# A change to a kernel

A Trainium2 kernel in Tile. Each change is traced through the code before it is run; then its result is given, and at the end why.

## The inputs

From the reference program:

~~~python
D_MODEL = 1024
BATCH = 1
SEQ = 256
DEPTH = 2
CTX_LEN = 256
GRID_W = 64
HEAD_DIM = 64
ROPE_BASE = 10000.0
BLOCK = 128
A_HEADS = 8
A_KV = 2
WINDOW = 128
B_HEADS = 8
B_KV = 2
LRU_WIDTH = D_MODEL
LRU_BLOCKS = 16
LRU_BLOCK_DIM = LRU_WIDTH // LRU_BLOCKS
CONV_W = 4
LRU_C = 8.0
D_FF = 4 * D_MODEL
N_BRANCH = 3
ALPHA = (2 * DEPTH) ** 0.25
BETA = (8 * DEPTH) ** -0.25
LN_EPS = 1e-5
RMS_EPS = 1e-6
NEG_INF = -1e30
IN_COLS = (A_HEADS + 2 * A_KV + B_HEADS + 2 * B_KV) * HEAD_DIM + 2 * LRU_WIDTH + N_BRANCH * D_MODEL
kernel_name = "hybrid_parallel_gated_dit_block"
_drawn_inputs = setup_inputs
def setup_inputs(seed: int = 0) -> dict:
    key = jax.random.key(seed)
    ks = jax.random.split(key, 32)
    f32 = jnp.float32
    L = DEPTH
    bd = LRU_BLOCK_DIM
    def nrm(k, shape, scale):
        return jax.random.normal(k, shape, f32) * scale
    u = jax.random.uniform(ks[17], (L, 2, LRU_WIDTH), f32, 0.9, 0.999)
    p = u ** (1.0 / LRU_C)
    c_lam = jnp.log(p) - jnp.log1p(-p)
    return {
        "x": nrm(ks[0], (BATCH, SEQ, D_MODEL), 1.0),
        "c": nrm(ks[1], (BATCH, D_MODEL), 1.0),
        "ctx": nrm(ks[2], (BATCH, CTX_LEN, D_MODEL), 1.0),
        "c_ctx": nrm(ks[3], (D_MODEL,), 1.0),
        "w_ada": nrm(ks[4], (L, D_MODEL, 6 * D_MODEL), D_MODEL ** -0.5),
        "b_ada": nrm(ks[5], (L, 6 * D_MODEL), 0.02),
        "w_in": nrm(ks[6], (L, D_MODEL, IN_COLS), D_MODEL ** -0.5),
        "a_sink": nrm(ks[7], (L, A_HEADS), 0.5),
        "b_q_gain": 1.0 + nrm(ks[8], (L, HEAD_DIM), 0.02),
        "b_k_gain": 1.0 + nrm(ks[9], (L, HEAD_DIM), 0.02),
        "c_conv_w": nrm(ks[10], (L, CONV_W, LRU_WIDTH), CONV_W ** -0.5),
        "c_conv_b": nrm(ks[11], (L, LRU_WIDTH), 0.02),
        "c_wr": nrm(ks[12], (L, 2, LRU_BLOCKS, bd, bd), bd ** -0.5),
        "c_br": nrm(ks[13], (L, 2, LRU_WIDTH), 0.02),
        "c_wi": nrm(ks[14], (L, 2, LRU_BLOCKS, bd, bd), bd ** -0.5),
        "c_bi": nrm(ks[15], (L, 2, LRU_WIDTH), 0.02),
        "c_lam": c_lam,
        "w_br_a": nrm(ks[18], (L, A_HEADS * HEAD_DIM, D_MODEL), BETA * (A_HEADS * HEAD_DIM) ** -0.5),
        "w_br_b": nrm(ks[19], (L, B_HEADS * HEAD_DIM, D_MODEL), BETA * (B_HEADS * HEAD_DIM) ** -0.5),
        "w_br_c": nrm(ks[20], (L, LRU_WIDTH, D_MODEL), BETA * LRU_WIDTH ** -0.5),
        "w_out": nrm(ks[21], (L, D_MODEL, D_MODEL), BETA * D_MODEL ** -0.5),
        "ln1_g": 1.0 + nrm(ks[22], (L, D_MODEL), 0.02),
        "ln1_b": nrm(ks[23], (L, D_MODEL), 0.02),
        "w_ff1": nrm(ks[24], (L, D_MODEL, D_FF), D_MODEL ** -0.5),
        "w_ff2": nrm(ks[25], (L, D_FF, D_MODEL), BETA * D_FF ** -0.5),
        "ln2_g": 1.0 + nrm(ks[26], (L, D_MODEL), 0.02),
        "ln2_b": nrm(ks[27], (L, D_MODEL), 0.02),
    }
def setup_inputs(seed=0):
    import zlib
    import numpy as np
    out = dict(_drawn_inputs(seed))
    spreads = {}
    factors = {'a_sink': 179.496,
     'b_q_gain': 30.032,
     'b_k_gain': 29.766,
     'c_conv_b': 3.864,
     'c_br': 51.4,
     'c_bi': 25.645}
    for name, (base, spread) in spreads.items():
        noise = np.random.default_rng([zlib.crc32(name.encode()), seed]).standard_normal(out[name].shape)
        drawn = base * np.exp(spread * noise) if base else spread * noise
        out[name] = __import__('jax').numpy.asarray(drawn.astype(out[name].dtype))
    for name, factor in factors.items():
        out[name] = (out[name] * factor).astype(out[name].dtype)
    return out
~~~

## The kernel

This version passes the check below. Parts that the changes do not touch are left out, as marked.

~~~python
from collections import deque
from contextlib import ExitStack
import concourse.bass as bass
import concourse.tile as tile
from concourse import mybir
from concourse._compat import with_exitstack
F32 = mybir.dt.float32
F32R = mybir.dt.float32r
AF = mybir.ActivationFunctionType
ALU = mybir.AluOpType
AX = mybir.AxisListType
D = 1024
KD = D // 128
SEQ = 256
T = 2 * SEQ
DEPTH = 2
HD = 64
FF = 4 * D
ALPHA = (2 * DEPTH) ** 0.25
LN_EPS = 1e-5
RMS_EPS = 1e-6
CTX, LAT = slice(0, SEQ), slice(SEQ, T)
BOTH = slice(0, T)
COL = dict(qA=0, kvA=512, qB=768, kvB=1280, xr=1536, yr=2560, g=3584)
VEC = {}
_VECS = [("c_conv_w", 64), ("c_conv_b", 16), ("c_br", 32), ("c_bi", 32), ("c_lam", 32),
         ("ln1_g", 16), ("ln1_b", 16), ("ln2_g", 16), ("ln2_b", 16), ("b_ada", 96)]
for _n, _k in _VECS:
    VEC[_n] = sum(VEC[n][1] for n in VEC), _k
NVEC = sum(k for _, k in _VECS)
class Kern:
    def __init__(self, tc, es, a):
        self.tc, self.nc, self.a = tc, tc.nc, a
        ec = es.enter_context
        self.pc = ec(tc.tile_pool(name="const", bufs=1))
        self.pl = ec(tc.tile_pool(name="layer", bufs=2))
        self.pg = ec(tc.tile_pool(name="gen", bufs=63))
        self.pw = ec(tc.tile_pool(name="w", bufs=4))
        self.pr = ec(tc.tile_pool(name="raw", bufs=3))
        self.pst = ec(tc.tile_pool(name="stats", bufs=4))
        self.psm = ec(tc.tile_pool(name="small", bufs=24))
        self.pp = ec(tc.tile_pool(name="psum", bufs=8, space=bass.MemoryType.PSUM))
        self.pd = ec(tc.tile_pool(name="dram", bufs=1, space=bass.MemoryType.DRAM))
        self.pe = 0.0
        self.flags = set()
        self.bg = deque()
        self.bg_next = 0.0
        self.hi_act = True
        self.tables = []
    def g(self, name, dt=F32, shape=(128, T)):
        return self.pg.tile(list(shape), dt, tag="g", name=name)
    def ps(self, name):
        return self.pp.tile([128, 512], F32, tag="ps", name=name)
    def sm(self, name, n):
        return self.psm.tile([128, n], F32, tag="sm", name=name)
    def mm(self, out, lhsT, rhs, start, stop, cost=None, **kw):
        n = rhs.free_size()
        self.pe += cost if cost is not None else max(n * 0.42, 107)
        self.nc.tensor.matmul(out, lhsT, rhs, start=start, stop=stop, **kw)
    def tp(self, out, in_):
        if in_.dtype != F32:
            in_ = in_.bitcast(F32)
        self.pe += 107
        n = in_.shape[0]
        self.nc.tensor.transpose(out, in_, self.ident if n == 128 else self.ident[0:n, 0:n])
    def act(self, out, in_, func, **kw):
        ins = self.nc.scalar.activation(out, in_, func, **kw).ins
        table = self.tables[-1][0] if self.tables else None
        if func != table and not (func == AF.Tanh and table in (AF.Exp, AF.Sigmoid, AF.Gelu_apprx_tanh)):
            self.tables.append((AF.Exp if func == AF.Tanh else func, []))
        self.tables[-1][1].append(ins)
    def order_tables(self):
        dep = mybir.DependencyInfo(mybir.DependencyClass.NoSync, mybir.DependencyReason.DATA)
        for (_, before), (_, after) in zip(self.tables, self.tables[1:]):
            for i in after:
                for j in before:
                    self.tc.add_manual_dep(i, j.name, dep)
    def copy(self, eng, out, in_):
        if eng == "a":
            self.nc.scalar.copy(out, in_)
        elif eng == "v":
            self.nc.vector.tensor_copy(out, in_)
        else:
            self.nc.gpsimd.tensor_copy(out, in_)
    def split(self, hi, lo, src, eng="a"):
        self.copy(eng, hi, src)
        self.nc.vector.tensor_tensor(lo, src, hi.bitcast(F32), op=ALU.subtract)
    def v(self, name, i):
        c = VEC[name][0] + i
        return self.vt[:, c:c + 1]
# ... lines 91 to 96 stand in the diff
            return w[r0:r0 + 128 * k, c0:c0 + 256].rearrange("(k p) c -> p k c", p=128)
        for l in range(DEPTH):
            win = a["w_in"][l]
            order = ("xr0 yr0 xr1 yr1 xr2 yr2 xr3 yr3 kvA kvB qA0 qA1 qB0 qB1",
                     "xr0 xr1 yr0 yr1 kvA xr2 yr2 kvB xr3 yr3 qA0 qA1 qB0 qB1")[l]
# ... lines 102 to 113 stand in the diff
            f2 = lambda q: [((l, "f2", q, n), cols(a["w_ff2"][l], 256 * n, 1024 * q), KD) for n in range(4)]
            U += f1(0) + f1(1) + f2(0) + f1(2) + f2(1) + f1(3) + f2(2) + f2(3)
        self.units = U
        self.u_dma = self.u_split = 0
        self.u_cur = -1
        self.raw, self.wt = {}, {}
        self.pieces = deque()
    def emit_dma(self, upto):
        while self.u_dma <= min(upto, len(self.units) - 1):
            i = self.u_dma
            _, src, k = self.units[i]
            raw = self.pr.tile([128, KD, 256], F32, tag="raw", name="raw")
            self.nc.sync.dma_start(out=raw[:, 0:k, :], in_=src)
            self.raw[i] = raw
            self.u_dma += 1
    def queue_split(self, i):
        if i >= len(self.units) or i < self.u_split:
            return
        assert i == self.u_split
        self.u_split += 1
        k = self.units[i][2]
        whi = self.pw.tile([128, KD, 256], F32R, tag="w", name="whi")
        wlo = self.pw.tile([128, KD, 256], F32R, tag="w", name="wlo")
        self.wt[i] = (whi, wlo)
        raw = self.raw.pop(i)
        for p in range(0, k, 2):
            def piece(p=p):
                self.split(whi[:, p:p + 2, :], wlo[:, p:p + 2, :], raw[:, p:p + 2, :],
                           "a" if self.hi_act else "v")
            self.pieces.append(piece)
    def flush_pieces(self):
        while self.pieces:
# ... lines 146 to 166 left out
    def tick(self):
# ... lines 168 to 170 left out
        if self.bg and self.pe >= self.bg_next:
            self.bg_step()
    def bg_step(self):
        cost, f, _ = self.bg.popleft()
        f()
        self.bg_next = self.pe + cost
    def drain_bg(self):
        while self.bg:
            self.bg.popleft()[1]()
    def ada_queue(self, l, blocks, extra=False):
        nb, st = len(blocks), {}
        rows_of = slice(0, 32 * nb)
        ks = 4 // nb
        def dma(i):
            pool, tag = (self.pw, "w") if extra and i == KD // ks - 1 else (self.pr, "raw")
            raw = pool.tile([128, ks, nb, 512], F32, tag=tag, name="raw_ada")
            src = self.a["w_ada"][l, 128 * ks * i:128 * ks * (i + 1), :].rearrange("(k p) c -> p k c", p=128)
            if nb == 4:
                self.nc.sync.dma_start(out=raw[:, 0].rearrange("p b c -> p (b c)"),
                                       in_=src[:, 0, 512 * blocks[0]:512 * blocks[0] + 2048])
            else:
                for j, b in enumerate(blocks):
                    self.nc.sync.dma_start(out=raw[:, :, j, :], in_=src[:, :, 512 * b:512 * b + 512])
            st[i] = raw
            if ks * (i + 1) == KD:
                st["b"] = self.g("b_ada")
                for j in range(nb):
                    b = 512 * blocks[j]
                    self.nc.sync.dma_start(out=st["b"][32 * j:32 * j + 32, :],
                                           in_=self.a["b_ada"][l, b:b + 512].partition_broadcast(32))
        def mms(i):
            if i == 0:
                st["ps"] = self.ps("ps_ada")
            raw = st.pop(i)
            for k in range(ks):
                kk = ks * i + k
                for j in range(nb):
                    self.mm(st["ps"][32 * j:32 * j + 32, :], self.silu[:, kk, :], raw[:, k, j, :],
                            kk == 0, kk == KD - 1, tile_position=(0, 32 * j))
            if ks * (i + 1) == KD:
                rows = self.g("ada_rows")
                self.nc.vector.tensor_tensor(rows[rows_of], st["ps"][rows_of], st["b"][rows_of], op=ALU.add)
                self.gate_rows(l, blocks, rows)
                self.ada_fin = lambda: self.ada_finish(l, blocks, rows)
        for i in range(KD // ks):
            self.ada_q.append((lambda i=i: dma(i), lambda i=i: mms(i)))
# ... lines 217 to 226 left out
    def ada_finish(self, l, blocks, rows):
# ... lines 228 to 235 left out
        for j, b in enumerate(blocks):
# ... lines 237 to 248 left out
        for b in blocks:
            what, hf = b // 2, b % 2
            if what in (1, 4):
                which = 0 if what == 1 else 1
# ... lines 253 to 263 left out
    def gate_rows(self, l, blocks, rows):
        gates = [(j, b) for j, b in enumerate(blocks) if b // 2 in (2, 5)]
# ... lines 266 to 273 left out
    def row(self, name, src):
        ts = []
        for hf in range(2):
            t = self.g(name)
            self.nc.sync.dma_start(out=t, in_=src[512 * hf:512 * hf + 512].partition_broadcast(128))
            ts.append(t)
# ... lines 280 to 282 left out
    def setup(self):
# ... lines 284 to 288 left out
        self.silu = pc.tile([128, KD, 32], F32, name="silu")
# ... lines 290 to 307 left out
        self.xd = self.pd.tile([SEQ, D], F32, name="xd")
        self.gd = self.pd.tile([DEPTH, 2, 2, D], F32, name="gd")
        self.ycd = self.pd.tile([KD, 128, T], F32, name="ycd")
# ... lines 311 to 318 left out
        vv = nc.vector
        vv.tensor_scalar(ab, lam, -1.0, None, op0=ALU.mult)
        vv.tensor_tensor(ab, ab, lam, op=ALU.max)
        self.act(e, ab, AF.Exp, scale=-1.0)
        vv.tensor_scalar(s, e, 2.0, None, op0=ALU.add)
        vv.reciprocal(s, s)
        vv.tensor_tensor(y, e, s, op=ALU.mult)
        vv.tensor_tensor(y2, y, y, op=ALU.mult)
        vv.memset(s, 1.0 / 19)
        for n in range(17, 0, -2):
            vv.tensor_tensor(s, s, y2, op=ALU.mult)
            vv.tensor_scalar(s, s, 1.0 / n, None, op0=ALU.add)
        vv.tensor_tensor(s, s, y, op=ALU.mult)
        vv.tensor_scalar(ab, lam, -1.0, 0.0, op0=ALU.mult, op1=ALU.max)
        vv.scalar_tensor_tensor(s, s, 2.0, ab, op0=ALU.mult, op1=ALU.add)
        vv.tensor_scalar(self.sp, s, 8.0, None, op0=ALU.mult)
        vv.tensor_scalar(self.spn, s, -8.0, None, op0=ALU.mult)
    def layer_consts(self, l):
# ... lines 337 to 343 left out
        for n in "qk":
            gt = row[:, 8 + HD * "qk".index(n):8 + HD * "qk".index(n) + HD]
# ... lines 346 to 355 left out
    def cm(self, w, xs, cols, b, k=KD, name="ps_cm"):
        whi, wlo = w
        n = cols.stop - cols.start
# ... lines 359 to 361 left out
        for i in range(k):
            xhi, xlo = xs[i]
            self.mm(o, whi[:, i, bs], xhi[:, cols], i == 0, False)
            self.mm(o, whi[:, i, bs], xlo[:, cols], False, False)
            self.mm(o, wlo[:, i, bs], xhi[:, cols], False, i == k - 1)
            self.tick()
            yield
        self.out = o
    def cm_now(self, *args, **kw):
        for _ in self.cm(*args, **kw):
            pass
        return self.out
    def first_ada(self, q):
        nc, c0 = self.nc, 256 * q
        for k in (2 * q, 2 * q + 1):
            t = self.g("xT")
            nc.sync.dma_start(out=t, in_=self.a["v_tokens"][128 * k:128 * k + 128, :])
            self.x.append(t)
        src = self.a["w_ada"][0, :, 0:2 * D].rearrange("r (j c) -> r j c", j=2)
        ws = []
        for k in range(KD):
            t = self.g("w_ada", shape=(128, 2, 256))
            nc.sync.dma_start(out=t, in_=src[128 * k:128 * k + 128, :, c0:c0 + 256])
            ws.append(t)
        return ws
    def first_mod(self, q, ws):
        p = self.ps("ps_ada")
        for k in range(KD):
            for j in range(2):
                self.mm(p[32 * j:32 * j + 32, 0:256], self.silu[:, k, :], ws[k][:, j, :], k == 0, k == KD - 1,
# ... lines 392 to 395 left out
    def first_h(self, q, rows):
# ... lines 397 to 406 left out
        for i in range(2):
# ... lines 408 to 411 left out
            hi, lo = self.g("h_hi", F32R), self.g("h_lo", F32R)
            self.split(hi, lo, h, "v")
            self.h.append((hi, lo))
        self.pin.append(last)
    def start(self):
# ... lines 417 to 421 left out
        ws.append(self.first_ada(3))
        self.lw = {c: self.lru_weights(0, c) for c in range(2)}
        rows = self.first_mod(0, ws[0])
        for q in range(4):
# ... lines 426 to 430 left out
            for k in range(2):
                for g in self.first[:4 if q < 2 else 2]:
                    if 2 * q + k < KD - 1:
# ... lines 434 to 438 left out
    def lru_weights(self, l, c):
        nc = self.nc
        raw = self.g("gw_raw", shape=(128, 4, 128))
        nc.sync.dma_start(out=raw, in_=self.a["v_gate"][l, c])
        hi, lo = self.gw[c % 2]
        nc.gpsimd.tensor_copy(hi, raw)
        nc.gpsimd.tensor_tensor(lo, raw, hi.bitcast(F32), op=ALU.subtract)
        return hi, lo
    def conv(self, l, c, p, cols):
# ... lines 448 to 451 left out
        xc, hi, lo = (t[:, cols] for t in self.xc[c])
        r3 = p.rearrange("p (s t) -> p s t", t=SEQ)
        x3 = xc.rearrange("p (s t) -> p s t", t=SEQ)
        nc.scalar.activation(xc, p, AF.Identity, scale=w(1), bias=self.v("c_conv_b", 8 * l + c))
        for j, d in ((0, -1), (2, 1), (3, 2)):
            lo_, n = max(0, -d), SEQ - abs(d)
            o = x3[:, :, lo_:lo_ + n]
            nc.vector.scalar_tensor_tensor(o, r3[:, :, lo_ + d:lo_ + d + n], w(j), o, op0=ALU.mult, op1=ALU.add)
        self.split(hi, lo, xc, "v")
    def gates(self, l, c):
        nc = self.nc
        whi, wlo = self.lw.pop(c)
        xc, hi, lo = self.xc[c]
        for d in range(2):
            ps = []
            for j in range(2):
                p = self.ps("ps_gate")
                i = 2 * d + j
                self.mm(p, whi[:, i, :], hi, True, False)
                self.mm(p, whi[:, i, :], lo, False, False)
                self.mm(p, wlo[:, i, :], hi, False, True)
                ps.append(p)
# ... lines 474 to 479 left out
    def lru_rest(self, l, batch, cols):
        nc, bg = self.nc, self.bg
# ... lines 482 to 484 left out
        for k in cd:
# ... lines 486 to 492 left out
            bg.append((self.LRU_PACE[l], f, True))
        for k in cd:
            def f(k=k):
# ... lines 496 to 500 left out
                st[k].append(q)
            bg.append((self.LRU_PACE[l], f, True))
        for k in cd:
# ... lines 504 to 506 left out
            bg.append((self.LRU_PACE[l], f, True))
# ... lines 508 to 513 left out
        bg.append((4 * self.LRU_PACE[l], f, True))
        for c in batch:
            for d in range(2):
# ... lines 517 to 524 left out
                bg.append((self.LRU_PACE[l], f, True))
            def f(c=c):
                hf, hb = st.pop((c, 0))[3], st.pop((c, 1))[3]
                yr = self.yr.pop(c)
                nc.vector.tensor_tensor(hf[:, cols], hf[:, cols], hb[:, cols], op=ALU.add)
                nc.vector.tensor_tensor(hf[:, cols], hf[:, cols], yr[:, cols], op=ALU.mult)
                st[c] = hf
                self.xc.pop(c)
            bg.append((self.LRU_PACE[l], f, True))
        for c in batch:
            bg.append((100, lambda c=c: nc.sync.dma_start(out=self.ycd[c][:, cols], in_=st.pop(c)[:, cols]), True))
    def lru(self, l):
        nc = self.nc
        cols = BOTH if l == 0 else LAT
# ... lines 539 to 546 left out
        def yr_blocks(b):
# ... lines 548 to 550 left out
            for i in range(2):
# ... lines 552 to 554 left out
                else:
                    p = self.cm_now(w, self.h, cols, i)
                self.yr[2 * b + i] = p
        def finish(b):
            rest = deque()
            for step in self.bg:
                if step[2]:
                    step[1]()
                else:
                    rest.append(step)
            self.bg = rest
            for c in (2 * b, 2 * b + 1):
                y = self.g("yr")
                self.act(y[:, cols], self.yr[c], AF.Gelu_apprx_tanh)
# ... lines 569 to 571 left out
            self.lru_rest(l, (2 * b, 2 * b + 1), cols)
# ... lines 573 to 616 left out
    def tm(self, w, tbs, evac, xs=None):
        xs = xs or self.h
        whi, wlo = w
        for tb in tbs:
# ... lines 621 to 623 left out
            for i in range(KD):
# ... lines 625 to 627 left out
                self.mm(o, hlo[:, ts], whi[:, i, :], False, i == KD - 1)
                self.tick()
                yield
            evac(tb, o)
    def post(self, x, nh, t, tabs, rs, stack):
        nc = self.nc
        x3 = x.rearrange("p (n d) -> p n d", d=HD)
        def norm():
            if rs is not None:
                nc.gpsimd.tensor_tensor(x3, x3, rs()[:, :, None].to_broadcast([128, nh, HD]), op=ALU.mult)
                if t is None:
                    nc.gpsimd.tensor_tensor(x3, x3, tabs[2][:, None, :].to_broadcast([128, nh, HD]), op=ALU.mult)
        def rope():
# ... lines 641 to 651 left out
            nc.vector.tensor_tensor(x3, x3, c[:, None, :].to_broadcast([128, nh, HD]), op=ALU.mult)
            nc.vector.tensor_tensor(x3, x3, u, op=ALU.add)
        return [(300 if rs is not None else 0, norm, False), (1000 if t is not None else 0, rope, False),
                (500, stack, False)]
    def queue_stages(self, lists):
        for st in zip(*lists):
            self.bg.extend(st)
    def rms_scale(self, ss, n):
        nc = self.nc
        self.act(ss[:, 0:n], ss[:, 0:n], AF.Sqrt, scale=1.0 / HD, bias=self.eps_rms)
        nc.vector.reciprocal(ss[:, 0:n], ss[:, 0:n])
    def sumsq(self, x, nh, out):
        nc = self.nc
        sq = self.g("sq", shape=(128, nh, HD))
        nc.gpsimd.tensor_tensor(sq, x.rearrange("p (n d) -> p n d", d=HD), x.rearrange("p (n d) -> p n d", d=HD),
                                op=ALU.mult)
        self.bg.append((400, lambda: nc.vector.tensor_reduce(out, sq, axis=AX.X, op=ALU.add), False))
    def kstack(self, l, br, tb, x):
        nc = self.nc
        ks = self.g("kstk", F32R, (128, 2, 2, 2, HD))
        x3 = x.rearrange("p (n d) -> p n d", d=HD)
        for r in range(2):
            nc.scalar.copy(ks[:, :, 0, r, :], x3)
        for r in range(2):
            nc.vector.tensor_tensor(ks[:, :, 1, r, :], x3, ks[:, :, 0, 0, :].bitcast(F32), op=ALU.subtract)
        self.ks[br, tb] = ks
        if all((br, t) in self.ks for t in range(4)):
            self.flags.add((l, "k", br))
    def qstack(self, l, br, gr, tb, x):
# ... lines 681 to 687 stand in the diff
    def heads(self, l, br, tbs, nh, x_of, tabs, stack, gr=None):
        if gr != 1 and br == "B":
            self.lists, self.ss = [], self.sm("ss", 32)
        if br == "B":
            lists, ss = self.lists, self.ss
            end = len(tbs) if gr is None else 2 * len(tbs)
        def evac(tb, o):
            x = self.g("qk", shape=(128, nh * HD))
            x_of(tb, o, x)
            t = tb - 2 if tb >= 2 else None
            if br == "A":
                self.queue_stages([self.post(x, nh, t, (self.rc, self.rs), None, lambda: stack(tb, x))])
                return
            i = nh * len(lists)
            self.sumsq(x, nh, ss[:, i:i + nh])
            lists.append(self.post(x, nh, t, tabs, lambda: ss[:, i:i + nh], lambda: stack(tb, x)))
            if len(lists) == end:
                self.bg.append((600, lambda: self.rms_scale(ss, nh * end), False))
                self.queue_stages(lists)
        return evac
    def kv(self, l, br):
        w = self.take((l, "kv" + br))
        self.vv[br] = self.g("v", shape=(128, 4, 128))
        def x_of(tb, o, x):
            self.nc.scalar.copy(self.vv[br][:, tb, :], o[:, 128:256])
            self.nc.scalar.copy(x, o[:, 0:128])
        yield from self.tm(w, range(4), self.heads(l, br, range(4), 2, x_of, self.tab["k"],
                                                   lambda tb, x: self.kstack(l, br, tb, x)))
    def q(self, l, br, gr):
        w = self.take((l, "q" + br, gr))
        tbs = (2, 3, 0, 1) if l == 0 else (2, 3)
        yield from self.tm(w, tbs, self.heads(l, br, tbs, 4, lambda tb, o, x: self.nc.scalar.copy(x, o),
                                              self.tab["q"], lambda tb, x: self.qstack(l, br, gr, tb, x), gr))
    def k_stage(self, br, gr):
        kt = []
        for x in range(2):
            p = self.ps("ps_kT")
            for tb in range(4):
                self.tp(p[:, 128 * tb:128 * tb + 128], self.ks[br, tb][:, gr, x].rearrange("p r d -> p (r d)"))
            t = self.g("kT", F32R)
            self.copy("av"[x], t, p)
            kt.append(t)
        self.kt = kt
    def q_stage(self, u):
        br, gr, tb = u
        qs = self.qs.pop(u)
        p = self.ps("ps_qT")
        for j in range(4):
            self.tp(p[:, 128 * j:128 * j + 128], qs[:, j].rearrange("p r d -> p (r d)"))
        t = self.g("qT", F32R, (128, 4, 128))
        self.copy("a", t, p.rearrange("p (j t) -> p j t", j=4))
        self.qt[u] = t
    def s_step(self, u, j0, st):
        nc = self.nc
        br, gr, tb = u
        lat = tb >= 2
        nk, nb = (T, 2) if lat else (SEQ, 1)
        qt = self.qt[u]
        banks = [self.ps("ps_s") for _ in range(nb)]
        sc = [banks[0][:, 0:nk], banks[1][:, 0:nk] if lat else banks[0][:, nk:2 * nk]]
        for i in range(2):
            for x in range(2):
                self.mm(sc[i], qt[:, j0 + i, :], st["kt"][x][:, 0:nk], x == 0, x == 1)
        mx, den = self.sm("mx", 2), self.sm("den", 2)
        if lat:
            for i in range(2):
                if br == "A":
                    b = tb - 2
                    o = sc[i][:, SEQ + 128 * (1 - b):SEQ + 128 * (1 - b) + 128]
# ... lines 757 to 765 left out
        ps = []
        for i in range(2):
# ... lines 768 to 770 left out
            self.act(p, sc[i], AF.Exp, scale=0.125, bias=mx[:, i:i + 1], accum_out=den[:, i:i + 1])
            ps.append(p)
        if br == "A":
            es = self.sm("es", 2)
            nc.vector.tensor_tensor(es, mx, self.sink[:, h0:h0 + 2], op=ALU.add)
            self.act(es, es, AF.Exp)
            nc.vector.tensor_tensor(den, den, es, op=ALU.add)
        nc.vector.reciprocal(den, den)
        for i in range(2):
            nc.vector.tensor_scalar(ps[i], ps[i], den[:, i:i + 1], None, op0=ALU.mult)
        st["p"] += ps
    def t_step(self, u, kc, st):
        p = self.ps("ps_pT")
        for j in range(4):
            self.tp(p[:, 128 * j:128 * j + 128], st["p"][j][:, 128 * kc:128 * kc + 128])
        t = self.g("pT", shape=(128, 4, 128))
        self.copy("a", t, p.rearrange("p (j t) -> p j t", j=4))
        st["pt"][kc] = t
    def pv_step(self, u, kc, st, last):
        br, gr, tb = u
        if kc == 0:
            st["o"] = self.ps("ps_pv")
        t = st["pt"].pop(kc)
        for j in range(2):
            self.mm(st["o"][64 * j:64 * j + 64, 0:256], self.vv[br][:, kc, 64 * gr:64 * gr + 64], t[:, j::2, :],
                    kc == 0, last, cost=228)
        if last:
            for i in range(2):
                hi, lo = (y[:, 128 * tb:128 * tb + 128] for y in self.y[br][2 * gr + i])
                self.split(hi, lo, st["o"][:, 128 * i:128 * i + 128])
    LAGS = ((1600, 6000, 1700, 3000, 700, 3), (1600, 6000, 1700, 3000, 700, 3))
    def attention(self, l):
        todo = deque((br, gr, tb) for br in "AB" for gr in range(2) for tb in ((2, 3, 0, 1) if l == 0 else (2, 3)))
        left = {br: sum(u[0] == br for u in todo) for br in "AB"}
        live = []
        s_next = t_next = 0.0
        lag_q, lag_s, lag_t, pace_s, pace_t, depth_u = self.LAGS[l]
        while todo or live:
            now, soonest, step = self.pe, None, None
            for un in live:
                u, st = un["u"], un["st"]
                opts = []
                if un["pv"] < un["t"]:
                    opts.append((un["t_at"][un["pv"]] + lag_t, "pv"))
                if un["s"] == 2 and un["t"] < un["n"]:
                    opts.append((max(un["s_at"] + lag_s, t_next), "t"))
                if un["s"] < 2:
                    opts.append((max(un["q_at"] + lag_q, s_next), "s"))
                for at, what in opts:
                    if at <= now:
                        step = (un, what)
                        break
                    soonest = at if soonest is None else min(soonest, at)
                if step:
                    break
            if step is None and todo and len(live) < depth_u:
                u = todo[0]
                br, gr, tb = u
                if (l, "k", br) in self.flags and (l, "q") + u in self.flags:
                    if tb == 2:
                        self.k_stage(br, gr)
                        if gr == 0:
                            self.y[br] = [(self.g("y_hi", F32R), self.g("y_lo", F32R)) for _ in range(4)]
                    todo.popleft()
                    self.q_stage(u)
                    live.append(dict(u=u, st=dict(p=[], pt={}, kt=self.kt), s=0, t=0, pv=0, n=4 if tb >= 2 else 2,
                                     t_at=[], q_at=self.pe))
                    yield
                    continue
                if not live:
                    yield "need"
                    continue
            if step is None:
                if self.idle_filler:
                    self.pe = soonest
                else:
                    yield "wait"
                continue
            un, what = step
            u, st = un["u"], un["st"]
            if what == "pv":
                last = un["pv"] == un["n"] - 1
                self.pv_step(u, un["pv"], st, last)
                un["pv"] += 1
                if last:
                    live.remove(un)
                    left[u[0]] -= 1
                    if left[u[0]] == 0:
                        self.flags.add((l, "y", u[0]))
            elif what == "t":
                self.t_step(u, un["t"], st)
                un["t"] += 1
                un["t_at"].append(self.pe)
                t_next = self.pe + pace_t
            else:
                self.s_step(u, 2 * un["s"], st)
                un["s"] += 1
                un["s_at"] = self.pe
                s_next = self.pe + (pace_s if u[2] >= 2 else pace_s / 2)
                if un["s"] == 2:
                    self.qt.pop(u)
# ... lines 872 to 882 stand in the diff
                        self.nc.sync.dma_start(out=yc[c][:, cols], in_=self.ycd[c][:, cols])
                else:
                    for c in range(3 * n - 3, min(3 * n, KD)):
                        hi, lo = self.g("y_hi", F32R), self.g("y_lo", F32R)
                        self.split(hi[:, cols], lo[:, cols], yc[c][:, cols], "a")
                        self.y["C"].append((hi, lo))
                    if n == 3:
                        self.flags.add((l, "y", "C"))
            for b in range(2):
# ... lines 892 to 898 stand in the diff
        k = KD if br == "c" else KD // 2
        while (l, "y", br.upper()) not in self.flags:
            yield "need"
        ys = self.y.pop(br.upper())
        for n in range(4):
            w = self.take((l, "br", br, n))
# ... lines 905 to 914 stand in the diff
                if last:
                    hi, lo = self.g("m_hi", F32R), self.g("m_lo", F32R)
                    self.split(hi[:, cols], lo[:, cols], m[:, cols], "a")
                    self.m[i] = (hi, lo)
    def start_residual(self, l, which):
        self.tbs = range(4) if l == 0 else range(2, 4)
        self.gate = {s: self.row("gate", self.gd[l, which - 1, s]) for s in range(2) if s or l == 0}
        self.stats = {tb: self.pst.tile([128, 4, 6], F32, tag="st", name="stats") for tb in self.tbs}
    def residual(self, n, tb, o, last):
        nc = self.nc
        hf, c = n // 2, slice(256 * (n % 2), 256 * (n % 2) + 256)
        t = self.g("res")[:, 0:256]
        x = self.x[tb][hf][:, c]
        nc.vector.tensor_tensor(t, o, self.gate[tb // 2][hf][:, c], op=ALU.mult)
        (nc.vector if last else nc.gpsimd).tensor_tensor(x, x, t, op=ALU.add)
        if last:
            nc.vector.bn_stats(self.stats[tb][:, n, :], x)
    def unit(self, key, w, xs, tbs, last):
        for _ in self.tm(w, tbs, lambda tb, o: self.residual(key[-1], tb, o, last), xs):
            pass
    def moments(self, tb):
        nc = self.nc
        mv, rstd = self.sm("mv", 2), self.sm("rstd", 1)
        nc.vector.bn_aggr(mv, self.stats.pop(tb))
        self.act(rstd, mv[:, 1:2], AF.Sqrt, bias=self.eps_ln)
        nc.vector.reciprocal(rstd, rstd)
        return mv[:, 0:1], rstd
    def ln_z(self, tb):
        mean, rstd = self.moments(tb)
        for z in self.x[tb]:
            for i in range(2):
                zc = z[:, 256 * i:256 * i + 256]
                self.nc.vector.tensor_scalar(zc, zc, mean, rstd, op0=ALU.subtract, op1=ALU.mult)
    def ln_t(self, tb):
        if tb % 2 == 0:
            self.zt = [self.ps("ps_z") for _ in range(4)]
        c = 128 * (tb % 2)
        for k in range(KD):
            z = self.x[tb][k // 4][:, 128 * (k % 4):128 * (k % 4) + 128]
            self.tp(self.zt[k // 2][:, 256 * (k % 2) + c:256 * (k % 2) + c + 128], z)
    def ln_h(self, l, which, s):
# ... lines 956 to 958 left out
        for k in range(KD):
            h = self.g("hf")[:, 0:SEQ]
            nc.scalar.activation(h, self.zt[k // 2][:, 256 * (k % 2):256 * (k % 2) + 256], AF.Identity,
                                 scale=self.dv("gs", *nxt, k, s), bias=self.dv("bs", *nxt, k, s))
            hi, lo = self.hn[k]
            nc.vector.tensor_copy(hi[:, c], h)
            (nc.gpsimd if s == 0 or k % 2 else nc.vector).tensor_tensor(lo[:, c], h, hi[:, c].bitcast(F32),
                                                                        op=ALU.subtract)
    def ln_rows(self, l, which):
        return [self.row("ln_row", self.a[f"ln{which}_{x}"][l]) for x in "gb"]
# ... lines 969 to 978 left out
    def tail_units(self, l, which, keys, xs):
# ... lines 980 to 982 left out
        else:
            self.hn = [(self.g("h_hi", F32R), self.g("h_lo", F32R)) for _ in range(KD)]
        if l:
            for tb, j in ((2, 0), (3, 0), (2, 1), (3, 1)):
# ... lines 987 to 991 left out
                elif j:
# ... lines 993 to 1029 left out
    def wout(self, l):
        self.start_residual(l, 1)
        self.x = {}
        for tb in self.tbs:
# ... lines 1034 to 1036 left out
            for hf in range(2):
                t = self.g("x")
                self.nc.sync.dma_start(out=t, in_=src[r, 512 * hf:512 * hf + 512])
                self.x[tb].append(t)
        for n in range(2):
            self.unit((l, "wo", n), self.take((l, "wo", n)), self.m_hl(), self.tbs, True)
        self.tail_units(l, 1, [(l, "wo", 2), (l, "wo", 3)], self.m_hl())
        self.m = {}
    def m_hl(self):
        return [self.m[i] for i in range(KD)]
    def ff1_evac(self, p, cols, f):
        nc = self.nc
        n = cols.stop - cols.start
# ... lines 1050 to 1052 left out
        self.split(f[0][:, cols], f[1][:, cols], r, "v")
    def mlp(self, l):
        cols = BOTH if l == 0 else LAT
        f = {}
        def f1(q, ns=range(4)):
            for n in ns:
                w = self.take((l, "f1", q, n))
                for b in range(2):
                    p = self.cm_now(w, self.h, cols, b)
                    t = (self.g("f_hi", F32R), self.g("f_lo", F32R))
                    self.ff1_evac(p, cols, t)
                    f.setdefault(q, []).append(t)
# ... lines 1065 to 1069 left out
        if l == 0:
            ws = [self.take((l, "f1", 0, 0)), self.take((l, "f1", 0, 1), prefetch=False)]
            f[0] = [(self.g("f_hi", F32R), self.g("f_lo", F32R)) for _ in range(4)]
# ... lines 1073 to 1096 left out
    def pair(self, main, filler, ratio):
        tm = tf = 0.0
        self.idle_filler = False
        hold = False
        def run(gen):
            t0 = self.pe
            r = next(gen, "end")
            return r, self.pe - t0
        while True:
            if self.idle_filler or (tm * ratio <= tf and not hold):
                r, d = run(main)
                if r == "end":
                    return
                tm += d
                if r is None:
                    continue
                if r == "need" and self.bg and self.idle_filler:
                    self.bg_step()
                    continue
                assert not (r == "need" and self.idle_filler)
                if r == "need":
                    tm = tf = 0.0
                hold = True
            r, d = run(filler)
            hold = False
            tf += d
            if r == "end":
                self.idle_filler = True
            elif r == "need":
                r, d = run(main)
                if r == "end":
                    return
                if r == "need":
                    self.bg_step()
                elif r == "wait":
                    self.pe += 200
    @staticmethod
    def run(gen):
        for _ in gen:
# ... lines 1136 to 1146 stand in the diff
            self.run(self.kv(l, "B"))
            self.run(self.q(l, "A", 0))
        def filler():
            if l == 0:
# ... lines 1151 to 1159 stand in the diff
            pass
# ... lines 1161 to 1168 stand in the diff
    nc = tc.nc
    K = Kern(tc, es, a)
    dbg = a.get("dbg", {})
    def dump(name, tiles):
        if name in dbg:
            for i, t in enumerate(tiles):
                nc.sync.dma_start(out=dbg[name][i], in_=t if t.dtype == F32 else t.bitcast(F32))
    K.dump = dump
    K.out_ap = out
    K.plan_units()
    K.setup()
    K.start()
    K.layer(0)
    K.layer(1)
    K.order_tables()
_INS = ['x', 'ctx', 'w_ada', 'b_ada', 'w_in', 'w_br_a', 'w_br_b', 'w_br_c', 'w_out', 'ln1_g', 'ln1_b',
        'w_ff1', 'w_ff2', 'ln2_g', 'ln2_b']
_OUTS = [((1, SEQ, D), 'float32')]
def _constants():
    import numpy as np
    inv = np.float32(10000.0) ** (-np.arange(16, dtype=np.float32) / np.float32(16))
    t = np.arange(SEQ)
    cos = np.zeros((SEQ, HD), np.float32)
    sin = np.zeros((SEQ, HD), np.float32)
    for h, pos in ((0, t // 64), (1, t % 64)):
        ang = pos.astype(np.float32)[:, None] * inv[None, :].astype(np.float32)
        for r, sgn in ((0, -1.0), (1, 1.0)):
# ... lines 1196 to 1205 left out
def _layout(i):
    import numpy as np
    rows = lambda *names: np.concatenate([i[n].reshape(-1, 128) for n in names])
    w = np.stack([i["c_wr"], i["c_wi"]], axis=2).reshape(DEPTH, 2, 2, KD, 2, 64, 64)
    w = w.transpose(0, 3, 4, 5, 1, 2, 6).reshape(DEPTH, KD, 2, 64, 4, 64)
    gate = np.zeros((DEPTH, KD, 2, 64, 4, 2, 64), np.float32)
    for b in range(2):
        gate[:, :, b, :, :, b] = w[:, :, b]
    return {
        "v_tokens": np.ascontiguousarray(np.concatenate([i["ctx"][0], i["x"][0]]).T),
        "v_cond": np.ascontiguousarray(rows("c_ctx", "c").T),
        "v_cols": np.ascontiguousarray(rows(*(n for n, _ in _VECS)).T),
        "v_layer": np.concatenate([i["a_sink"], i["b_q_gain"], i["b_k_gain"]], axis=1),
        "v_gate": gate.reshape(DEPTH, KD, 128, 4, 128),
    }
def kernel(**inputs):
# ... lines 1222 to 1224 left out
    from concourse import mybir as _mybir
    from concourse.bass_utils import run_bass_kernel_spmd as _run
# ... lines 1227 to 1240 left out
~~~

## The check

Each version is built for the chip and then run in the instruction-level simulator with its race detector on. The run must end, and the outputs must be finite and agree with the reference within bounds. A version can fail by a data race, a semaphore race, a deadlock, NaN or inf, wrong values, a read of memory that it has not written, or a refusal by the build. The simulator fills memory that was never written with NaN and refuses most reads of bytes that still belong to an earlier tile. Tile gives a tile its slot at its first write; tiles of one tag take their slots in the order in which the code first writes them, while other ready work may be reordered; a deadlock over slots is found when the kernel is built. The race detector takes semaphore waits and drains, with what follows from them, as order. Queue order serves between TensorE's matmuls and transposes, except in the row-tile case below; on another engine it does not order a compute instruction's write after an earlier compute instruction's read, whatever the distance. It also counts as data races, when nothing orders them, two engines on one PSUM bank and 32-partition quadrant, reads included; two matmuls from different row tiles of one tiling mode into one bank and quadrant; and two Pool instructions in which different Q7 cores both read or both write the same 16 partitions, the cores being counted from each operand's start partition. A wait on an engine's compute instruction covers its earlier compute instructions. Most reads of SBUF or PSUM bytes last written under another tensor's name are refused, padding included.

## Change 1, to the kernel above

~~~diff
--- before.py
+++ after.py
@@ -91,6 +91,8 @@
     def vr(self, name, i, n):
         c = VEC[name][0] + i
         return self.vt[:, c:c + n]
+    MERGE = ([('g', 'a'), ('br', 'a'), ('g', 'b'), ('br', 'b'), ('g', 'c'), ('br', 'c')],
+             [('g', 'a'), ('g', 'c'), ('br', 'a'), ('br', 'c'), ('g', 'b'), ('br', 'b')])
     def plan_units(self):
         a, U = self.a, []
         def cols(w, c0, r0=0, k=KD):
@@ -102,12 +104,13 @@
             for n in order.split():
                 key = (n,) if n[:2] == "kv" else (n[:2], int(n[2]))
                 U.append(((l,) + key, cols(win, COL[key[0]] + 256 * sum(key[1:])), KD))
-            for j, br in enumerate("abc"):
-                k = KD if br == "c" else KD // 2
+            for what, br in self.MERGE[l]:
                 for n in range(4):
-                    U.append(((l, "g", br, n), cols(win, COL["g"] + 1024 * j + 256 * n), KD))
-                for n in range(4):
-                    U.append(((l, "br", br, n), cols(a["w_br_" + br][l], 256 * n, 0, k), k))
+                    if what == "g":
+                        U.append(((l, "g", br, n), cols(win, COL["g"] + 1024 * "abc".index(br) + 256 * n), KD))
+                    else:
+                        k = KD if br == "c" else KD // 2
+                        U.append(((l, "br", br, n), cols(a["w_br_" + br][l], 256 * n, 0, k), k))
             for n in range(4):
                 U.append(((l, "wo", n), cols(a["w_out"][l], 256 * n), KD))
             f1 = lambda q: [((l, "f1", q, n), cols(a["w_ff1"][l], 1024 * q + 256 * n), KD) for n in range(4)]
@@ -681,7 +684,7 @@
         nc = self.nc
         qs = self.g("qstk", F32R, (128, 4, 2, HD))
         x3 = x.rearrange("p (n d) -> p n d", d=HD)
-        nc.scalar.copy(qs[:, :, 0, :], x3)
+        (nc.gpsimd.tensor_copy if True else nc.scalar.copy)(qs[:, :, 0, :], x3)
         nc.vector.tensor_tensor(qs[:, :, 1, :], x3, qs[:, :, 0, :].bitcast(F32), op=ALU.subtract)
         self.qs[br, gr, tb] = qs
         self.flags.add((l, "q", br, gr, tb))
@@ -872,11 +875,13 @@
             yield
     def merge_gates(self, l, br):
         cols = BOTH if l == 0 else LAT
-        self.tg = []
+        self.tg[br] = []
         for n in range(4):
             w = self.take((l, "g", br, n))
             if br == "c":
                 if n == 0:
+                    while any(step[2] for step in self.bg):
+                        self.bg_step()
                     self.y["C"] = []
                     yc = [self.g("yc") for c in range(KD)]
                     for c in range(KD):
@@ -892,7 +897,7 @@
                 yield from self.cm(w, self.h, cols, b)
                 t = self.g("tg")
                 self.act(t[:, cols], self.out, AF.Tanh, scale=0.5)
-                self.tg.append(t)
+                self.tg[br].append(t)
     def merge_branch(self, l, br, first, last):
         nc = self.nc
         cols = BOTH if l == 0 else LAT
@@ -905,10 +910,10 @@
             for b in range(2):
                 yield from self.cm(w, ys, cols, b, k)
                 i = 2 * n + b
-                t = self.tg[i][:, cols]
+                t = self.tg[br][i][:, cols]
                 nc.vector.scalar_tensor_tensor(t, t, 1.0, self.out, op0=ALU.add, op1=ALU.mult)
                 if first:
-                    self.m[i] = self.tg[i]
+                    self.m[i] = self.tg[br][i]
                     continue
                 m = self.m[i]
                 nc.vector.tensor_tensor(m[:, cols], m[:, cols], t, op=ALU.add)
@@ -1136,11 +1141,10 @@
             pass
     def layer(self, l):
         a = self.a
-        if l == 0:
-            for g in ((4, 5, 6, 7), (8, 9, 10, 11)):
-                self.ada_queue(0, g)
+        for g in ((4, 5, 6, 7), (8, 9, 10, 11)):
+            self.ada_queue(l, g)
         self.layer_consts(l)
-        self.ks, self.qs, self.qt, self.vv, self.y, self.m = {}, {}, {}, {}, {}, {}
+        self.ks, self.qs, self.qt, self.vv, self.y, self.m, self.tg = {}, {}, {}, {}, {}, {}, {}
         self.lru(l)
         if l == 0:
             self.run(self.kv(l, "A"))
@@ -1151,9 +1155,12 @@
                 yield from self.q(l, "A", 1)
             yield from self.q(l, "B", 0)
             yield from self.q(l, "B", 1)
-            for br in "abc":
-                yield from self.merge_gates(l, br)
-                yield from self.merge_branch(l, br, br == "a", br == "c")
+            brs = [br for what, br in self.MERGE[l] if what == "br"]
+            for what, br in self.MERGE[l]:
+                if what == "g":
+                    yield from self.merge_gates(l, br)
+                else:
+                    yield from self.merge_branch(l, br, br == brs[0], br == brs[-1])
         fl = filler()
         self.pair(self.attention(l), fl, (1.2, 1.2)[l])
         for _ in fl:
@@ -1161,8 +1168,7 @@
         self.h = None
         self.wout(l)
         if l == 0:
-            for g in ((0, 1, 2, 3), (4, 5, 6, 7), (8, 9, 10, 11)):
-                self.ada_queue(1, g)
+            self.ada_queue(1, (0, 1, 2, 3))
         self.mlp(l)
 @with_exitstack
 def hybrid_block_kernel(es: ExitStack, tc: tile.TileContext, a: dict, out: bass.AP):
~~~

### Trace

1. Hunks in diff order.
 - `MERGE`: a class constant. Layer 0 keeps a, b, c; layer 1 becomes g-a, g-c, br-a, br-c, g-b, br-b.
 - `plan_units`: emits the weight units in that order (tags "raw", "w").
 - `qstack`: the hi copy moves from ScalarE to GpSimd (`qs[:, :, 0, :]`, SBUF, F32R).
 - `merge_gates`: `self.tg` is kept per branch; for "c", a loop runs `bg_step` while flagged steps remain.
 - `merge_branch`: reads `self.tg[br][i]`; the first branch's tiles become `self.m`.
 - `layer`: ada groups 4-7 and 8-11 are queued at the start of each layer; `self.tg` is reset; the filler follows `MERGE`; the layer 0 MLP queues only layer 1's blocks 0-3.

2. Unit order against take order. Layer 0 planned: g a 0-3, br a 0-3, and so on, as before. Layer 1 planned: g a, g c, br a, br c, g b, br b. The filler walks the same `self.MERGE[l]`, with `take((l, "g", br, n))` and `take((l, "br", br, n))` for n = 0..3. Column offsets: `COL["g"] + 1024 * "abc".index(br) + 256 * n` gives 5632 for c, n = 0, the old value with j = 2. k is 8 for c, else 4. The orders agree.

3. The GpSimd copy. Is the operand legal? `x` and `qs` are both SBUF tiles of tag "g"; no PSUM is touched. GpSimd already writes an F32R hi in `nc.gpsimd.tensor_copy(hi, raw)`. `lo` is `x3` minus the hi actually stored, so rounding is compensated. Could stale bytes be read across Q7 cores? The GpSimd page of the Trainium skill warns about a Pool instruction reading partitions that a different core wrote. Here each operand starts at partition 0, so core k handles 16k..16k+15 throughout, and the Vector subtract is a cross-engine dependency that Tile orders. Closed.

4. The `ycd` reads. Layer 1 reaches g c sooner. Could `dma_start(out=yc[c]..., in_=self.ycd[c]...)` be traced before the LRU store that fills it? The stores are steps of `self.bg` flagged True, and `while any(step[2] for step in self.bg): self.bg_step()` empties them first. The unflagged steps popped on the way are run in queue order, as before. `finish` calls `lru_rest` inside `lru`, before the filler. Closed by that loop.

5. `tg` aliasing. Layer 1: `brs` is ["a", "c", "b"]. For a, `first` is true, and `self.m[i] = self.tg["a"][i]`. For c, m += t. For b, `last` is true, and m_hi/m_lo are split. The sum is over the same three terms. `merge_gates` for c no longer replaces a's list, since each branch has its own key. Values hold.

6. ada. `ada_queue(1, (4..7))` and `(8..11)` are now queued at the start of layer 1. nb = 4, so ks = 1 and 8 steps per group; 16 steps in all, the number layer 0 already has. The consumer of `ada_q` is in lines left out. Blocks 0-3 of layer 1 are still made during the layer 0 MLP, before the next layer's h needs their scale and shift. The printed lines show nothing against this.

7. Slots of tag "g": `bufs=63`, one slot per tile whatever its shape. Is the layer 1 merge order within 63?
 - `self.h`: 8 hi/lo pairs, 16 tiles, now live until g b, which comes after br c.
 - tg a: 8 tiles, live until the end (they become m).
 - tg c: 8 tiles, live until br c.
 - `yc`: 8 tiles at n = 0. At n = 1, chunks 0-2 are split, at n = 2 chunks 3-5, at n = 3 chunks 6-7. Each split ends one yc and starts two y tiles, so 16 by the end.
 At the end of g c these alone are 16 + 8 + 8 + 16 = 48.

8. What attention holds at that same point. `k_stage` gives kT 2; each unit has qT 1, four `p` tiles and some pT; `depth_u` is 3. Further: kstk 4 per branch until its second `k_stage`, v 1 per branch, qstk 4 per branch in layer 1 (tb 2, 3 for two groups), and y 8 per branch. yA stays live through br a, which comes after g c.

9. Totals at the end of g c, for each possible place of attention:
 - A just done, B not begun: 48 + yA 8 + ks B 4 + qs B 4 + v B 1 = 65.
 - B part done, in its last unit: 48 + yA 8 + yB at least 4 + v 1 + qT or p, kT: 64 or more.
 - B all done: 48 + 8 + 8 = 64.
 - A still running: 48 + yA 4 to 8 + ks B 4 + qs B 4 + v 2 + kT 2 + p 4 to 12: 68 and up.
 Each is above 63. The old order had at g c: h 16 + m 8 + tg 8 + yC 16 = 48 with yA and yB already consumed, because br b preceded g c and waited on flag "y","B".

10. Can a later accessor free a slot out of code order? First writes of "g" are in code order, but other ready work may run. br a writes no new "g" tile: `scalar_tensor_tensor(t, t, 1.0, self.out, ...)` is in place. If only the 64th tile is stuck and yA is complete, br a's matmuls might run ahead and free yA. That escape needs PSUM banks, also one tag of 8, taken in order.

11. How much is attention really over? PE cost in layer 1: one unit is about 0.4 (q) + 1.7 (s) + 1.7 (t) + 1.8 (pv) plus half a `k_stage`, near 6 us; 8 units give about 48 us. Filler: q B 10, g a 20.6, g c 20.6, so about 51 us by the end of g c. At ratio 1.2 attention has then had at most about 42 us, if it started at once; a "need" at the start would make it later. So attention is live during g c, with several units' `p` and pT on top: a demand around 70, not 64.

12. The cycle. A yC or tg c write waits for a slot. h frees only after g b, traced later and ending in its own tg writes. tg c frees after br c, which needs all of yC. tg a waits on br a and later merges. yA frees after br a, and where A is still running yA needs `p` tiles first written after the stuck tile. B's `p`, pT and y are likewise behind it. Stuck tg c blocks and score blocks hold PSUM banks meanwhile, closing off the escape of step 10 in most interleavings.

13. Weighing. Values, the GpSimd copy and the `ycd` read close on printed lines. The fault met first is the slot demand of tag "g" in layer 1: tg a, tg c and yC held together while attention still runs. It would show as a slot deadlock at build. Uncertainty remains in the hidden pacing and in how far ready work runs ahead. The forecast is a deadlock.

Verdict before the run: it deadlocks (chance of passing: 27 in 100).

### Result

The version deadlocked.

~~~text
DeadlockException: Deadlock detected!
Tile pT_12749 (needed by I-12750, InstTensorCopy from kernel.py::80) is waiting for a slot of tag 'g' of pool 'gen' (bufs=63); all of that tag's slots are held by h_hi_9166, h_hi_9168, h_hi_9170, h_hi_9172, h_hi_9174, h_hi_9176, h_hi_9178, h_hi_9180, h_lo_9167, h_lo_9169, h_lo_9171, h_lo_9173, h_lo_9175, h_lo_9177, h_lo_9179, h_lo_9181, kT_12333, kT_12340, p_12584, p_12586, p_12640, p_12642, qT_12706, tg_11737, tg_11818, tg_11915, tg_11988, tg_12077, tg_12155, tg_12277, tg_12355, tg_12426, tg_12473, tg_12591, tg_12653, tg_12728, v_10576, y_hi_11311, y_hi_11313, y_hi_11315, y_hi_11317, y_hi_122 [cut]
Tile whi_12915 (needed by I-12923, InstTensorCopy from kernel.py::80) is waiting for a slot of tag 'w' of pool 'w' (bufs=4); all of that tag's slots are held by whi_12655, whi_12792, wlo_12656, wlo_12793.
Tile ps_s_12829 (needed by I-12832, InstMatmult from kernel.py::59) is waiting for a slot of tag 'ps' of pool 'psum' (bufs=8); all of that tag's slots are held by ps_cm_12730, ps_cm_12804, ps_pT_12744, ps_pT_12813, ps_pv_12680, ps_s_12757, ps_s_12758, ps_s_12828.
Tile raw_12983 (needed by I-12984, InstDMACopy from kernel.py::129) is waiting for a slot of tag 'raw' (without tag= or offset=, a tile's tag is its name) of pool 'raw' (bufs=3); all of that tag's slots are held by raw_12657, raw_12794, raw_12917.
If the tiles on a line above must be live at the same time, raise bufs= for their tag or give some of them another tag.
  line 1243, in kernel: with _tile.TileContext(nc) as tc:
~~~

## Trying a fix

Steps 9 and 12 found this. `pT_12749` waits on tag "g" of 63; the visible names include 16 h, 13 tg, 4 p, 2 kT, 1 qT and 1 v before the cut in the y names. Layer 1's `MERGE` must consume yA before g c adds tg c and yC.

~~~diff
--- before.py
+++ after.py
@@ -93,5 +93,5 @@
         return self.vt[:, c:c + n]
     MERGE = ([('g', 'a'), ('br', 'a'), ('g', 'b'), ('br', 'b'), ('g', 'c'), ('br', 'c')],
-             [('g', 'a'), ('g', 'c'), ('br', 'a'), ('br', 'c'), ('g', 'b'), ('br', 'b')])
+             [('g', 'a'), ('br', 'a'), ('g', 'c'), ('br', 'c'), ('g', 'b'), ('br', 'b')])
     def plan_units(self):
         a, U = self.a, []
~~~

Branch a's eight y tiles free before g c, and attention gets the span of br a to finish its last units. With attention over, g c and br c need 48 plus yB 8, or 56 of 63. While the last unit still runs, p, pT, kT and v come on top, so late attention could still overflow. The plan and the filler both read `MERGE`, so takes stay in order. The left-out ada consumer is a smaller risk. A pass is likely. Chance of passing: 79 in 100.

The patched version passed the check.

The pass confirms that moving `('br', 'a')` before `('g', 'c')` is enough; it was not run on a chip, and no run tested the other hunks alone. The patch cures the fault for the check. It gives up taking g c before br a but keeps c before b. The first cause's "must" is too strong: layer 1 uses 256 of 512 columns in y, yc and tg tiles, so packing them is another place.

## Why change 1 failed

Tag "g" gives every tile one of `bufs=63` slots until its last reader, in an order fixed by first writes in the code. A merge order is therefore safe only if those of the gates, C's inputs, `self.h` and attention's tiles that are live at the same time fit together. Before the change br a and br b came before g c, so neither attention branch nor its y tiles were live beside C's.

On a chip. The build stops while the instructions are being ordered, so no program exists and nothing reaches a chip.

The trace in hindsight. Steps 7 to 9 decided it, with the case "B part done" as the one the message fits.

Step 11 is off in "several units' `p` and pT on top". The list shows four `p`, one unit's worth, and no pT. Its "demand around 70" is not refuted, since holders stop at 63 and the rest of g c was still to come.

Step 12 opens with "A yC or tg c write waits for a slot"; the tile waiting is `pT_12749`. Its case of A still running is not the one met, since one v remains.

The result settles step 10's doubt: nothing ran ahead to free a slot. Step 6 rested on left-out lines and step 11 on estimated pacing; the patched version's pass bears out step 6 for the ada queue.

To carry over. When a change reorders phases that share one slot tag with interleaved work, add up, at each point of the new order, every tile that is live there, whether its last reader now comes later or its first write now comes sooner, together with the other work's tiles at that moment, against `bufs`. Then check whether each holder's release depends, directly or through other tiles that wait for slots, on the tile that waits.
